# A change to a kernel

A Trainium2 kernel in Tile for eight cores. Each change is traced through the code before it is run; then its result is given, and at the end why.

## The inputs

From the reference program:

~~~python
D_MODEL = 1024
BATCH = 1
SEQ = 512
DEPTH = 1
M_HEADS = 4
M_V_WIDTH = 2 * D_MODEL
M_QK_WIDTH = D_MODEL
M_DV = M_V_WIDTH // M_HEADS
M_DK = M_QK_WIDTH // M_HEADS
M_CHUNK = 128
CONV_K = 4
A_HEADS = D_MODEL // 128
A_DH = 64
A_QK_WIDTH = A_HEADS * 2 * A_DH
A_V_WIDTH = A_HEADS * 2 * A_DH
Q_BLOCK = 128
REL_BUCKETS = 32
REL_MAX_DIST = 128
EPS = 1e-6
SPLITS = (M_QK_WIDTH, M_QK_WIDTH, M_V_WIDTH, M_V_WIDTH, M_V_WIDTH, M_HEADS, M_HEADS,
          A_QK_WIDTH, A_QK_WIDTH, A_V_WIDTH, A_V_WIDTH, D_MODEL, D_MODEL)
N_IN = 3 * M_QK_WIDTH - M_QK_WIDTH + 3 * M_V_WIDTH + 2 * M_HEADS + 2 * A_QK_WIDTH + 2 * A_V_WIDTH + 2 * D_MODEL
kernel_name = "hybrid_mlstm_diffattn_gated_block"
_drawn_inputs = setup_float32
def setup_float32(seed: int = 0) -> dict:
    key = jax.random.key(0)
    ks = jax.random.split(key, 24)
    nrm = jax.random.normal
    f32 = jnp.float32
    x = nrm(ks[0], (BATCH, SEQ, D_MODEL), f32)
    c = nrm(ks[1], (BATCH, D_MODEL), f32)
    norm_g = 1.0 + 0.05 * nrm(ks[2], (DEPTH, D_MODEL), f32)
    w_ada = 0.5 * D_MODEL ** -0.5 * nrm(ks[3], (DEPTH, D_MODEL, 3 * D_MODEL), f32)
    b_ada = 0.02 * nrm(ks[4], (DEPTH, 3 * D_MODEL), f32)
    w_in = D_MODEL ** -0.5 * nrm(ks[5], (DEPTH, D_MODEL, N_IN), f32)
    b_i = 0.1 * nrm(ks[6], (DEPTH, M_HEADS), f32)
    b_f = jnp.linspace(3.0, 6.0, M_HEADS, dtype=f32)[None] + 0.1 * nrm(ks[7], (DEPTH, M_HEADS), f32)
    b_if = jnp.concatenate([b_i, b_f], axis=-1)
    conv_w = CONV_K ** -0.5 * nrm(ks[8], (DEPTH, CONV_K, 2 * M_QK_WIDTH), f32)
    conv_b = 0.02 * nrm(ks[9], (DEPTH, 2 * M_QK_WIDTH), f32)
    mnorm_g = 1.0 + 0.05 * nrm(ks[10], (DEPTH, M_V_WIDTH), f32)
    w_proj_m = M_V_WIDTH ** -0.5 * nrm(ks[11], (DEPTH, M_V_WIDTH, D_MODEL), f32)
    lam_q1 = 0.1 * nrm(ks[12], (DEPTH, A_DH), f32)
    lam_k1 = 0.1 * nrm(ks[13], (DEPTH, A_DH), f32)
    lam_q2 = 0.1 * nrm(ks[14], (DEPTH, A_DH), f32)
    lam_k2 = 0.1 * nrm(ks[15], (DEPTH, A_DH), f32)
    anorm_g = 1.0 + 0.05 * nrm(ks[16], (DEPTH, A_V_WIDTH), f32)
    w_proj_a = A_V_WIDTH ** -0.5 * nrm(ks[17], (DEPTH, A_V_WIDTH, D_MODEL), f32)
    w_out = D_MODEL ** -0.5 * nrm(ks[18], (DEPTH, D_MODEL, D_MODEL), f32)
    rel_bias = 0.5 * nrm(ks[19], (REL_BUCKETS, A_HEADS), f32)
    final_g = 1.0 + 0.05 * nrm(ks[20], (D_MODEL,), f32)
    return {"x": x, "c": c, "norm_g": norm_g, "w_ada": w_ada, "b_ada": b_ada, "w_in": w_in,
            "b_if": b_if, "conv_w": conv_w, "conv_b": conv_b, "mnorm_g": mnorm_g, "w_proj_m": w_proj_m,
            "lam_q1": lam_q1, "lam_k1": lam_k1, "lam_q2": lam_q2, "lam_k2": lam_k2, "anorm_g": anorm_g,
            "w_proj_a": w_proj_a, "w_out": w_out, "rel_bias": rel_bias, "final_g": final_g}
def setup_float32(seed=0):
    import zlib
    import numpy as np
    out = dict(_drawn_inputs(seed))
    spreads = {}
    factors = {'norm_g': 5.159,
     'b_ada': 4.244,
     'conv_b': 186.133,
     'mnorm_g': 8.0,
     'lam_q1': 8.0,
     'lam_k1': 5.171,
     'lam_q2': 64.0,
     'lam_k2': 8.0,
     'anorm_g': 8.0,
     'rel_bias': 3.319}
    for name, (base, spread) in spreads.items():
        noise = np.random.default_rng([zlib.crc32(name.encode()), seed]).standard_normal(out[name].shape)
        drawn = base * np.exp(spread * noise) if base else spread * noise
        out[name] = __import__('jax').numpy.asarray(drawn.astype(out[name].dtype))
    for name, factor in factors.items():
        out[name] = (out[name] * factor).astype(out[name].dtype)
    return out
def setup_inputs():
    return {k: jnp.asarray(v).astype(jnp.bfloat16) for k, v in setup_float32(0).items()}
~~~

## The kernel

This version passes the check below.

~~~python
import math
import numpy as np
import concourse.bass as bass
from concourse import mybir
from concourse.kernels.custom_comms.operand import DstId, remote_transfer
from concourse.libnrt import PhysicalAddress, get_dma_mask_from_physical, logical_to_physical_core_id
BF = mybir.dt.bfloat16
F32 = mybir.dt.float32
I32 = mybir.dt.int32
ALU = mybir.AluOpType
ACT = mybir.ActivationFunctionType
AX = mybir.AxisListType
GROUPS = [list(range(8))]
EPS = 1e-6
BIG = 1e30
ALL8 = ("core_a", "core_b", "hbm")
def input_shard_spec():
    return {
        "w_ada": (None, None, ALL8),
        "b_ada": (None, ALL8),
        "mnorm_g": (None, ALL8),
        "anorm_g": (None, ALL8),
        "rel_bias": (None, ALL8),
    }
def _route(arm, rank):
    dst = arm.logical - arm.logical % 8 + rank
    phys = logical_to_physical_core_id(dst, arm.pa.node_id, trn_type="TRN2")
    return PhysicalAddress.from_phys(phys, arm.pa.node_id)
def _t5_bucket(n):
    max_exact = 16
    nf = np.maximum(n, 1).astype(np.float32)
    large = max_exact + (
        np.log(nf / np.float32(max_exact)) / np.float32(math.log(128 / max_exact)) * np.float32(16)
    ).astype(np.int32)
    large = np.minimum(large, 31)
    return np.where(n < max_exact, n, large)
def _const_pack():
    import ml_dtypes
    r = np.arange(128)
    ident = (r[:, None] == r[None, :]).astype(np.float32)
    anti = (r[:, None] == 127 - r[None, :]).astype(np.float32)
    tri = (r[:, None] <= r[None, :]).astype(np.float32)
    sel = ((r[:, None] % 32) == (r[None, :] % 32)).astype(np.float32) / 1024.0
    mask = np.where(r[:, None] > r[None, :], BIG, 0.0).astype(np.float32)
    pack = np.concatenate([ident, sel, anti, tri, mask], axis=1).astype(ml_dtypes.bfloat16)
    m = np.arange(640)
    rel = 511 - m
    oh = np.zeros((33, 640), np.float32)
    buck = _t5_bucket(np.maximum(rel, 0))
    for i in range(640):
        if rel[i] >= 0:
            oh[buck[i], i] = 1.0
        else:
            oh[32, i] = 1.0
    return pack, oh.astype(ml_dtypes.bfloat16)
def kernel(tc, ins, outs):
    nc = tc.nc
    pack_np, oh_np = _const_pack()
    pack_d = nc.inline_tensor(pack_np, name="cpack")
    oh_d = nc.inline_tensor(oh_np, name="onehot")
    pid = nc.sync.partition_id()
    hd = pid // 2
    pidv = nc.vector.partition_id()
    hdv = pidv // 2
    qoff = 256 * hd + 1024 * (pid % 2)
    chv = 2 * hdv + 8 * (pidv % 2)
    from contextlib import ExitStack
    with ExitStack() as st:
        P = st.enter_context(tc.tile_pool(name="sb", bufs=1))
        R2 = st.enter_context(tc.tile_pool(name="rot", bufs=2))
        PS = st.enter_context(tc.tile_pool(name="ps", bufs=1, space=bass.MemoryType.PSUM))
        ET = mybir.EngineType
        region = ExitStack()
        region.enter_context(tc.manual_schedule(engines={ET.PE, ET.Activation, ET.DVE, ET.SP}))
        DR = st.enter_context(tc.tile_pool(name="dr", bufs=1, space=bass.MemoryType.DRAM))
        def sb(shape, dt, name, tag=None):
            return P.tile(shape, dt, name=name, **({"tag": tag} if tag else {}))
        def pa(name):
            return PS.tile([128, 512], F32, name=name, tag="a", bufs=4)
        def pb(name):
            return PS.tile([128, 512], F32, name=name, tag="b", bufs=4)
        def bfv(t, b):
            return t[:].bitcast(BF).rearrange("p (b c) -> p b c", b=b)
        V, S, G, T = nc.vector, nc.scalar, nc.gpsimd, nc.tensor
        cp = sb([128, 640], BF, "cp")
        S.dma_start(out=cp[:, 0:256], in_=pack_d[:, 0:256])
        ident = cp[:, 0:128]
        anti = cp[:, 256:384]
        maskb = cp[:, 512:640]
        prm = sb([32, 128], BF, "prm")
        S.dma_start(out=prm[0:8, :], in_=ins["c"][0].rearrange("(r p) -> r p", p=128))
        ohs = sb([33, 640], BF, "ohs")
        tabc = sb([33, 1], BF, "tabc")
        V.memset(tabc[:], -BIG)
        xo = sb([64, 1024], BF, "xo")
        nc.sync.dma_start(out=xo[:], in_=ins["x"][0][bass.ds(64 * pid, 64), :])
        ada = sb([128, 8, 384], BF, "ada", "r6")
        adv = ins["w_ada"][0].rearrange("(k p) n -> p k n", p=128)
        S.dma_start(out=ada[:, 0:2, :], in_=adv[:, 0:2, :])
        S.dma_start(out=ada[:, 2:8, :], in_=adv[:, 2:8, :])
        nc.sync.dma_start(out=prm[8:16, :], in_=ins["norm_g"][0].rearrange("(r p) -> r p", p=128))
        nc.sync.dma_start(out=prm[16:19, :], in_=ins["b_ada"][0].rearrange("(r p) -> r p", p=128))
        xt = sb([128, 4, 1024], BF, "xt", "r8")
        xv = ins["x"][0].rearrange("(i p) n -> p i n", p=128)
        for i in range(4):
            nc.sync.dma_start(out=xt[:, i, :], in_=xv[:, i, :])
        ogs = [sb([128, 8, 256], BF, f"og{s}") for s in range(2)]
        for s in range(2):
            G.memset(ogs[s][0 : (64, 96)[s]], 0.0)
        warm = sb([128, 512], BF, "warm")
        V.memset(warm[:], 0.0)
        wt = sb([128, 1], F32, "wt")
        V.memset(wt[:], 0.0)
        S.activation(wt[:], wt[:], ACT.Exp)
        onesf = sb([128, 128], F32, "onesf")
        V.memset(onesf[:], 1.0)
        vext = sb([128, 4, 257], BF, "vext")
        V.memset(vext[:, :, 256:257], 1.0)
        raws = [sb([128, 515], BF, f"raw{f}") for f in range(2)]
        for f in range(2):
            V.memset(raws[f][:, 0:3], 0.0)
        zero4 = sb([128, 4], F32, "zero4")
        V.memset(zero4[:], 0.0)
        epsc = sb([128, 1], F32, "epsc")
        V.memset(epsc[:], EPS)
        lfp = sb([128, 4], F32, "lfp")
        V.memset(lfp[:, 0:1], 0.0)
        scr = sb([1, 16], F32, "scr")
        V.memset(scr[:, bass.ds(chv, 2)], 0.0)
        idf = sb([128, 128], F32, "idf")
        V.tensor_copy(idf[:], ident)
        self_ = sb([128, 128], F32, "self")
        V.tensor_copy(self_[:], cp[:, 128:256])
        def dummies(n, name):
            t = pb("warm" + name)
            for i in range(n):
                T.matmul(t[:], lhsT=warm[:, 0:128], rhs=warm[:], start=True, stop=True)
        def rsqrt(out, x, n, name, p=128, fill=()):
            fill = list(fill)
            def gap():
                if fill:
                    fill.pop(0)()
            y = R2.tile([p, n], F32, name="rq_y" + name, tag="rqy" + name)
            t = R2.tile([p, n], F32, name="rq_t" + name, tag="rqt" + name)
            xh = R2.tile([p, n], F32, name="rq_x" + name, tag="rqx" + name)
            V.tensor_scalar(y[:].bitcast(I32), x.bitcast(I32), -0.5, 1597463007.0, ALU.mult, ALU.add)
            V.tensor_scalar_mul(xh[:], x, -0.5)
            for it in range(2):
                if n == 1:
                    V.tensor_scalar(t[:], y[:], y[:], xh[:], ALU.mult, ALU.mult)
                else:
                    V.tensor_mul(t[:], y[:], y[:])
                    gap()
                    V.tensor_mul(t[:], t[:], xh[:])
                gap()
                V.scalar_tensor_tensor(out if it == 1 else y[:], t[:], 1.5, y[:], ALU.add, ALU.mult)
                if it == 0:
                    gap()
            while fill:
                gap()
        def gather(out_ap, in_ap, stream, pattern, rearr=False):
            with tc.collective(replica_groups=GROUPS, shared_outs=[out_ap], sems=1, stream=stream) as cc:
                (recv,) = cc.sems
                kw = {"rearrange": pattern} if rearr else {"repeat": pattern}
                inc = cc.remote_dma_broadcast_einops(out_ap, in_ap, remote_sem=recv, **kw)
                cc.wait_inc(recv, inc, acquire=[out_ap])
        dummies(7, "0")
        p = pb("prmt")
        T.transpose(bfv(p, 1)[:, 0, 0:8], prm[0:8, :], ident[0:8, 0:8])
        cc0 = sb([128, 8], F32, "cc0")
        V.tensor_copy(cc0[:], bfv(p, 1)[:, 0, 0:8])
        ch = sb([128, 8], F32, "ch")
        V.tensor_scalar_mul(ch[:], cc0[:], 0.5)
        th = sb([128, 8], F32, "cth")
        S.activation(th[:], cc0[:], ACT.Tanh, scale=0.5)
        xss = sb([64, 2], F32, "xss")
        j0 = R2.tile([64, 512], BF, name="jx0", tag="junk")
        S.activation(j0[:], xo[:, 0:512], ACT.Square, scale=1.0 / 32, accum_out=xss[:, 0:1])
        j1 = R2.tile([64, 512], BF, name="jx1", tag="junkv")
        V.scalar_tensor_tensor(
            j1[:], xo[:, 512:1024], 1.0 / 1024, xo[:, 512:1024], ALU.mult, ALU.mult, accum_out=xss[:, 1:2]
        )
        cact = sb([128, 8], F32, "cact")
        V.scalar_tensor_tensor(cact[:], th[:], 1.0, ch[:], ALU.add, ALU.mult)
        chl = sb([128, 8, 2], BF, "chl")
        V.tensor_copy(chl[:, :, 0], cact[:])
        xr = sb([64, 1], F32, "xr")
        V.tensor_scalar(xr[:], xss[:, 0:1], xss[:, 1:2], EPS, ALU.add, ALU.add)
        V.tensor_sub(chl[:, :, 1], cact[:], chl[:, :, 0])
        dummies(2, "a")
        mpk = sb([128, 67], F32, "mpk")
        rsqrt(xr[:], xr[:], 1, "x", p=64)
        p = pb("modp")
        for q in range(4):
            for j in range(3):
                c0 = 8 * j + 2 * q
                for k in range(2 * q, 2 * q + 2):
                    T.matmul(
                        p[:, c0 : c0 + 2],
                        lhsT=ada[:, k, 128 * j : 128 * j + 128],
                        rhs=chl[:, k, :],
                        start=k == 2 * q,
                        stop=k == 2 * q + 1,
                    )
            if q < 3:
                dummies(1, f"m{q}")
        pp = pb("prmt2")
        T.transpose(bfv(pp, 1)[:, 0, 0:19], prm[0:19, :], ident[0:19, 0:19])
        pc = sb([128, 19], F32, "pc")
        V.tensor_copy(pc[:], bfv(pp, 1)[:, 0, 0:19])
        msum = sb([128, 3], F32, "msum")
        V.reduce_sum(msum[:], p[:, 0:24].rearrange("p (j q) -> p j q", j=3), axis=AX.X)
        V.tensor_add(mpk[:, 64:67], msum[:], pc[:, 16:19])
        rrp = pb("rrp")
        T.matmul(rrp[:, 0:64], lhsT=xr[:].to_broadcast([64, 128]), rhs=idf[0:64, 0:64], start=True, stop=True)
        V.tensor_copy(mpk[:, 0:64], rrp[:, 0:64])
        modg = sb([128, 8, 67], F32, "modg")
        gather(modg[:], mpk[:], "mod", "R p f -> S p R f")
        rrep = modg[:, :, 0:64]
        wA = sb([128, 8, 1024], BF, "wA", "r16b")
        w_qk, w_qa, w_ka, w_vg = wA[:, :, 0:256], wA[:, :, 256:384], wA[:, :, 384:512], wA[:, :, 512:904]
        V.tensor_copy(w_vg[0:1, 0, 0:1], mpk[0:1, 64:65])
        xT = [pa(f"xT{i}") for i in range(4)]
        for i in range(4):
            for k in range(8):
                T.transpose(
                    bfv(xT[k // 2], 2)[:, k % 2, 128 * i : 128 * i + 128],
                    xt[:, i, 128 * k : 128 * k + 128],
                    ident,
                )
        dummies(3, "1")
        win = ins["w_in"][0].rearrange("(k p) n -> p k n", p=128)
        def wload(tile_ap, off, width, k0=0, k1=8):
            nc.sync.dma_start(out=tile_ap, in_=win[:, k0:k1, bass.ds(off, width)])
        wload(w_vg[:, 0:4, 0:256], 2048 + 256 * pid, 256, 0, 4)
        wload(w_vg[:, 0:4, 256:384], 10248 + 128 * pid, 128, 0, 4)
        nc.sync.dma_start(out=w_vg[:, :, 384:392], in_=win[:, :, 8192:8200])
        wload(w_vg[:, 4:8, 0:256], 2048 + 256 * pid, 256, 4, 8)
        wload(w_vg[:, 4:8, 256:384], 10248 + 128 * pid, 128, 4, 8)
        bif = sb([128, 8], BF, "bif")
        prm2 = sb([83, 128], BF, "prm2")
        rrow = sb([1, 640], BF, "rrow")
        TT = sb([128, 512], BF, "TT")
        lams = sb([128, 4, 64], BF, "lams")
        def lamload(i, n):
            nc.sync.dma_start(out=lams[:, i, :], in_=ins[n][0].partition_broadcast(128))
        wload(w_qk[:, 0:4, :], qoff, 256, 0, 4)
        nc.sync.dma_start(out=bif[:], in_=ins["b_if"][0].partition_broadcast(128))
        nc.sync.dma_start(out=tabc[0:32, :], in_=ins["rel_bias"][:, :])
        wload(w_qk[:, 4:8, :], qoff, 256, 4, 8)
        nc.sync.dma_start(out=ohs[:], in_=oh_d[:, :])
        nc.sync.dma_start(out=prm2[0:64, :], in_=ins["conv_w"][0].rearrange("t (r p) -> (t r) p", p=128))
        lamload(0, "lam_q1")
        wload(w_qa, 8200 + 128 * pid, 128)
        nc.sync.dma_start(out=prm2[64:80, :], in_=ins["conv_b"][0].rearrange("(r p) -> r p", p=128))
        nc.sync.dma_start(out=prm2[80:82, :], in_=ins["mnorm_g"][0].rearrange("(r p) -> r p", p=128))
        lamload(1, "lam_k1")
        wload(w_ka, 9224 + 128 * pid, 128)
        nc.sync.dma_start(out=prm2[82:83, :], in_=ins["anorm_g"][0].rearrange("(r p) -> r p", p=128))
        lamload(2, "lam_q2")
        nc.sync.dma_start(out=cp[:, 256:640], in_=pack_d[:, 256:640])
        lamload(3, "lam_k2")
        mod = sb([128, 24], F32, "mod")
        Acol = sb([128, 8], F32, "Acol")
        xrt = sb([128, 8, 512], F32, "xrt", "r16")
        hT = sb([128, 8, 512], BF, "hT")
        def xscale(k, r0, r1):
            V.tensor_mul(
                xrt[:, k, 64 * r0 : 64 * r1].rearrange("p (r t) -> p r t", t=64),
                bfv(xT[k // 2], 2)[:, k % 2, 64 * r0 : 64 * r1].rearrange("p (r t) -> p r t", t=64),
                rrep[:, r0:r1, :],
            )
        def hact(k, sl):
            return S.activation(
                hT[:, k, sl], xrt[:, k, sl], ACT.Identity, bias=mod[:, k : k + 1], scale=Acol[:, k : k + 1]
            )
        V.tensor_copy(mod[:].rearrange("p (r j) -> p r j", r=8), modg[:, :, 64:67])
        xscale(0, 0, 4)
        V.scalar_tensor_tensor(Acol[:], mod[:, 8:16], 1.0, pc[:, 8:16], ALU.add, ALU.mult)
        hact(0, slice(0, 256))
        xscale(0, 4, 8)
        hact(0, slice(256, 512))
        gb = sb([128, 8], BF, "gb")
        for k in range(1, 8):
            xscale(k, 0, 8)
            if k == 4:
                V.tensor_scalar_mul(gb[:], mod[:, 16:24], 0.5)
            if k in (1, 4, 7):
                lastv = V.tensor_scalar(
                    hT[:, k, :], xrt[:, k, :], Acol[:, k : k + 1], mod[:, k : k + 1], ALU.mult, ALU.add
                )
            else:
                lasts = hact(k, slice(0, 512))
        def proj_feat(w, c0, name):
            ps = pa(name)
            for k in range(8):
                T.matmul(ps[:], lhsT=w[:, k, c0 : c0 + 128], rhs=hT[:, k, :], start=k == 0, stop=k == 7)
            return ps
        def proj_tok(w, n, i, name):
            ps = pa(name)
            for k in range(8):
                T.matmul(
                    ps[:, 0:n],
                    lhsT=hT[:, k, 128 * i : 128 * i + 128],
                    rhs=w[:, k, 0:n],
                    start=k == 0,
                    stop=k == 7,
                )
            return ps
        vps = [pb(f"v{i}") for i in range(4)]
        def vmm(k, part, tiles):
            sl = (slice(0, 256), slice(256, 392))[part]
            for i in tiles:
                mm = T.matmul(
                    vps[i][:, sl],
                    lhsT=hT[:, k, 128 * i : 128 * i + 128],
                    rhs=w_vg[:, k, sl],
                    start=k == 0 and part == 0,
                    stop=k == 7,
                    skip_group_check=True,
                )
            return mm
        vmm(0, 0, (0, 1))
        vmm(0, 0, (2, 3))
        vmm(1, 0, range(4))
        vmm(0, 1, range(4))
        vmm(1, 1, range(4))
        grep = sb([128, 1024], BF, "grep")
        def gate_row(h):
            p = pa(f"grp{h}")
            for j in range(4):
                T.matmul(
                    p[:, 128 * j : 128 * j + 128],
                    lhsT=gb[:, 4 * h + j : 4 * h + j + 1].to_broadcast([128, 128]),
                    rhs=ident,
                    start=True,
                    stop=True,
                )
            S.copy(grep[:, 512 * h : 512 * h + 512], p[:])
        for k in range(2, 7):
            for part in range(2):
                vmm(k, part, range(4))
            if k in (4, 5):
                gate_row(k - 4)
        for i in range(4):
            for part in range(2):
                lastm = vmm(7, part, (i,))
        vas = sb([128, 4, 128], BF, "vas")
        gts = sb([128, 4, 8], F32, "gts")
        region.close()
        region.enter_context(tc.manual_schedule(engines={ET.PE, ET.Activation, ET.DVE, ET.SP}))
        region.enter_context(tc.issue_after(lasts.ins))
        region.enter_context(tc.issue_after(lastv.ins))
        region.enter_context(tc.issue_after(lastm.ins))
        for i in range(4):
            V.tensor_add(gts[:, i, :], vps[i][:, 384:392], bif[:])
        fi = sb([128, 4], F32, "fi")
        V.tensor_copy(fi[:], gts[:, :, bass.ds(hdv + 4, 1)].rearrange("p a b -> p (a b)"))
        fa = sb([128, 4], F32, "fa")
        V.scalar_tensor_tensor(fa[:], fi[:], -1.0, fi[:], ALU.mult, ALU.min)
        ii = sb([128, 4], F32, "ii")
        V.tensor_copy(ii[:], gts[:, :, bass.ds(hdv, 1)].rearrange("p a b -> p (a b)"))
        fe = sb([128, 4], F32, "fe")
        S.activation(fe[:], fa[:], ACT.Exp)
        f1 = sb([128, 4], F32, "f1")
        f2 = sb([128, 4], F32, "f2")
        fy = sb([128, 4], F32, "fy")
        fx = sb([128, 4], F32, "fx")
        lf = sb([128, 4], F32, "lf")
        V.tensor_scalar(f1[:], fe[:], 3.0, 6.0, ALU.mult, ALU.add)
        V.scalar_tensor_tensor(f2[:], fe[:], 6.0, fe[:], ALU.add, ALU.mult)
        V.tensor_mul(f1[:], f1[:], fe[:])
        V.tensor_scalar_add(f2[:], f2[:], 6.0)
        for i in range(4):
            S.copy(vext[:, i, 0:256], vps[i][:, 0:256])
            S.copy(vas[:, i, :], vps[i][:, 256:384])
        qaT = sb([128, 512], BF, "qaT")
        kaT = sb([128, 512], BF, "kaT")
        ps = proj_feat(w_qk, 0, "qk0")
        V.tensor_copy(raws[0][:, 3:515], ps[:])
        V.reciprocal(f2[:], f2[:])
        for c0 in (0, 320):
            p = pa("rp")
            T.matmul(p[0:1, 0:320], lhsT=tabc[:], rhs=ohs[:, c0 : c0 + 320], start=True, stop=True)
            S.copy(rrow[:, c0 : c0 + 320], p[0:1, 0:320])
        wG = sb([128, 8, 384], BF, "wG", "r6")
        wload(wG[:, :, 0:128], 11272 + 128 * pid, 128)
        w_o = sb([128, 8, 256], BF, "w_o")
        wload(w_o[:], 4096 + 256 * pid, 256)
        wload(wG[:, :, 128:256], 13320 + 128 * pid, 128)
        w_z = sb([128, 8, 256], BF, "w_z")
        wload(w_z[:], 6144 + 256 * pid, 256)
        rra = rrow[:]
        nc.sync.dma_start(out=TT[:], in_=bass.AP(tensor=rra.tensor, offset=rra.offset, ap=[[640, 1], [1, 128], [1, 512]]))
        wload(wG[:, :, 256:384], 12296 + 128 * pid, 128)
        wpv = ins["w_proj_m"][0].rearrange("(r f p) n -> p f r n", f=2, p=128)
        def bulk1(t, v, q):
            nc.sync.dma_start(out=t[:, 2 * q : 2 * q + 2, :], in_=v[:, 2 * q : 2 * q + 2, :])
        w_pm = [sb([128, 8, 1024], BF, f"w_pm{f}", "r16" if f == 0 else None) for f in range(2)]
        for q in range(3):
            bulk1(w_pm[0], wpv[:, 0], q)
        p = pb("prm2t")
        T.transpose(bfv(p, 1)[:, 0, 0:83], prm2[:, :], ident[0:83, 0:83])
        p2 = sb([128, 83], F32, "p2")
        V.tensor_copy(p2[:], bfv(p, 1)[:, 0, 0:83])
        cw = sb([128, 4, 2], F32, "cw")
        cwv = p2[:, 0:64].rearrange("p (t r) -> p t r", t=4)
        V.tensor_scalar_mul(cw[:], cwv[:, :, bass.ds(chv, 2)], 0.5)
        cb = sb([128, 2], F32, "cb")
        V.tensor_scalar_mul(cb[:], p2[:, bass.ds(chv + 64, 2)], 0.5)
        trif = sb([128, 128], F32, "trif")
        gcol = sb([128, 3], F32, "gcol")
        V.tensor_mul(fy[:], f1[:], f2[:])
        qkown = sb([128, 2, 512], BF, "qkown")
        qkx = sb([128, 2, 2, 512], BF, "qkx")
        accs = [R2.tile([128, 512], F32, name=f"cacc{f}", tag="cacc") for f in range(2)]
        def conv0(f):
            S.activation(
                accs[f][:], raws[f][:, 0:512], ACT.Identity, bias=cb[:, f : f + 1], scale=cw[:, 0, f : f + 1]
            )
        def convj(f, j):
            V.scalar_tensor_tensor(
                accs[f][:], raws[f][:, j : j + 512], cw[:, j, f : f + 1], accs[f][:], ALU.mult, ALU.add
            )
        def conv_silu(f):
            tq = R2.tile([128, 512], BF, name="tq", tag="tq")
            S.activation(tq[:], accs[f][:], ACT.Tanh)
            return V.scalar_tensor_tensor(qkown[:, f, :], tq[:], 1.0, accs[f][:], ALU.add, ALU.mult)
        conv0(0)
        S.activation(fx[:], fy[:], ACT.Exp)
        convj(0, 1)
        V.scalar_tensor_tensor(f2[:], fe[:], 1.0, fx[:], ALU.add, ALU.add)
        V.scalar_tensor_tensor(f1[:], fe[:], 1.0, fx[:], ALU.add, ALU.subtract)
        convj(0, 2)
        V.reciprocal(f2[:], f2[:])
        convj(0, 3)
        V.scalar_tensor_tensor(f1[:], f1[:], 2.0, f2[:], ALU.mult, ALU.mult)
        ps = proj_feat(w_qk, 128, "qk1")
        S.copy(raws[1][:, 3:515], ps[:])
        conv0(1)
        V.tensor_copy(trif[:], cp[:, 384:512])
        convj(1, 1)
        V.tensor_add(fy[:], fy[:], f1[:])
        conv_silu(0)
        convj(1, 2)
        V.scalar_tensor_tensor(lf[:], fi[:], 0.0, fy[:], ALU.min, ALU.subtract)
        convj(1, 3)
        V.tensor_tensor_scan(lfp[:, 1:4], lf[:, 0:3], zero4[:, 0:3], 0.0, ALU.add, ALU.add)
        ps = proj_feat(w_qa, 0, "qa")
        S.mul(qaT[:], ps[:], 0.125)
        nlam = sb([128, 1], F32, "nlam")
        lj = sb([128, 2, 64], F32, "lj")
        ls = sb([128, 2], F32, "ls")
        le = sb([128, 2], F32, "le")
        for i in range(2):
            V.tensor_mul(lj[:, i, :], lams[:, 2 * i, :], lams[:, 2 * i + 1, :])
        V.reduce_sum(ls[:], lj[:], axis=AX.X)
        V.tensor_scalar_mul(gcol[:, 0:2], p2[:, 80:82], 0.5)
        V.tensor_scalar_mul(gcol[:, 2:3], p2[:, 82:83], 0.5 * 0.8)
        lastc = conv_silu(1)
        ps = proj_feat(w_ka, 0, "ka")
        S.activation(le[:], ls[:], ACT.Exp)
        lastk = S.copy(kaT[:], ps[:])
        pls = {}
        def bias(i):
            W = 128 * (i + 1)
            pls[i] = [(pa if i == 0 else pb)(f"L{i}{m}") for m in range(2)]
            for m in range(2):
                T.matmul(pls[i][m][:, 0:W], lhsT=anti, rhs=TT[:, 384 - 128 * i : 512], start=True, stop=False)
        Fp = pa("Fp")
        arp = pa("arep")
        zap = pa("za")
        za = sb([128, 4, 128], BF, "za")
        def zamm(i):
            for k in range(8):
                T.matmul(
                    zap[:, 128 * i : 128 * i + 128],
                    lhsT=hT[:, k, 128 * i : 128 * i + 128],
                    rhs=wG[:, k, 0:128],
                    start=k == 0,
                    stop=k == 7,
                )
        zamm(0)
        zamm(1)
        T.matmul(Fp[:, 0:4], lhsT=trif[:], rhs=lf[:], start=True, stop=False)
        T.matmul(Fp[:, 0:4], lhsT=onesf[:], rhs=lfp[:], start=False, stop=True)
        zamm(2)
        zamm(3)
        bias(3)
        V.scalar_tensor_tensor(nlam[:], le[:, 1:2], -(0.8 - 0.6), le[:, 0:1], ALU.add, ALU.subtract)
        Fc = sb([128, 4], F32, "Fc")
        tza = sb([128, 512], BF, "tza")
        S.activation(tza[:], zap[:], ACT.Tanh, scale=0.5)
        ac = sb([128, 4], F32, "ac")
        V.tensor_copy(Fc[:], Fp[:, 0:4])
        V.tensor_sub(ac[:], ii[:], Fc[:])
        ahl = sb([128, 4, 2], BF, "ahl")
        V.tensor_copy(ahl[:, :, 0], ac[:])
        V.tensor_sub(ahl[:, :, 1], ac[:], ahl[:, :, 0])
        nm = sb([128, 4, 2], F32, "nm")
        ll = sb([128, 4, 2], F32, "ll")
        rl = sb([128, 4, 2], F32, "rl")
        dgs, pts = {}, {}
        def logits(i):
            W = 128 * (i + 1)
            pl = pls[i]
            for m in range(2):
                T.matmul(
                    pl[m][:, 0:W],
                    lhsT=qaT[64 * m : 64 * m + 64, 128 * i : 128 * i + 128],
                    rhs=kaT[64 * m : 64 * m + 64, 0:W],
                    start=False,
                    stop=True,
                )
        def combine(i):
            W = 128 * (i + 1)
            V.reciprocal(rl[:, i, :], ll[:, i, :])
            cc_ = R2.tile([128, 1], F32, name="cc_", tag="cc_")
            V.scalar_tensor_tensor(cc_[:], ll[:, i, 0:1], rl[:, i, 1:2], nlam[:], ALU.mult, ALU.mult)
            dg = sb([128, 128], BF, f"dg{i}")
            V.tensor_scalar_mul(dg[:], ident, cc_[:])
            dgs[i] = dg
        aT = sb([128, 4, 4, 128], BF, "aT")
        def atrans(i):
            tp = pb(f"at{i}")
            for kb in range(i + 1):
                for m, r in ((0, ident), (1, dgs[i][:])):
                    T.matmul(
                        tp[:, 128 * kb : 128 * kb + 128],
                        lhsT=pts[i, m][:, 128 * kb : 128 * kb + 128],
                        rhs=r,
                        start=m == 0,
                        stop=m == 1,
                    )
            W = 128 * (i + 1)
            S.copy(aT[:, i, 0 : i + 1, :].rearrange("p a b -> p (a b)"), tp[:, 0:W])
        bulk1(w_pm[0], wpv[:, 0], 3)
        w_pa = sb([128, 8, 1024], BF, "w_pa", "r16b")
        V.tensor_copy(w_pa[0:1, 0, 0:1], qkown[0:1, 1, 0:1])
        for q in range(4):
            bulk1(w_pa, ins["w_proj_a"][0].rearrange("(k p) n -> p k n", p=128), q)
        for q in range(4):
            bulk1(w_pm[1], wpv[:, 1], q)
        w_out = sb([128, 8, 1024], BF, "w_out")
        wov = ins["w_out"][0].rearrange("(k p) n -> p k n", p=128)
        fg = sb([128, 256], BF, "fg")
        for q in range(4):
            nc.sync.dma_start(
                out=fg[32 * q : 32 * q + 32, :],
                in_=ins["final_g"][256 * q : 256 * q + 256].partition_broadcast(32),
            )
        region.close()
        with tc.collective(replica_groups=GROUPS, shared_outs=[qkx[:]], sems=1, stream="qk") as cc:
            (recv,) = cc.sems
            for arm in tc.SwitchCoreId([ET.Pool], n=256):
                rank = arm.logical % 8
                sends = []
                for to, mask in ((rank ^ 1, 0x00FF), (rank, 0xFF00)):
                    dst = _route(arm, to)
                    sends.append(
                        remote_transfer(
                            dst_ids=[DstId(rid=dst.rid, pnc=dst.pnc)],
                            dma_engine_mask=mask,
                            remote_sem=recv.sem,
                            src=qkown[:].rearrange("p f t -> p (f t)"),
                            dst=qkx[:, rank % 2].rearrange("p f t -> p (f t)"),
                        )
                    )
                cc.remote_dma_fused(sends)
            cc.wait_inc(recv, 16, acquire=[qkx[:]])
        region.enter_context(tc.manual_schedule(engines={ET.PE, ET.Activation, ET.DVE, ET.SP}))
        Pm, last, Es = [], {}, {}
        M = sb([128, 512], F32, "M")
        Md = sb([128, 4, 128], F32, "Md")
        def reduce(i, m):
            V.reduce_max(nm[:, i, m : m + 1], pls[i][m][:, 0 : 128 * (i + 1)], axis=AX.X, negate=True)
        def expo(i, m):
            pt = sb([128, 128 * (i + 1)], BF, f"pt{i}{m}")
            S.activation(
                pt[:],
                pls[i][m][:, 0 : 128 * (i + 1)],
                ACT.Exp,
                bias=nm[:, i, m : m + 1],
                accum_out=ll[:, i, m : m + 1],
            )
            pts[i, m] = pt
        def Erest(j):
            if j not in Es:
                Es[j] = R2.tile([128, 512], BF, name="E", tag="E")
            if j < 3:
                last["E"] = S.activation(
                    Es[j][:, 128 : 512 - 128 * j], M[:, 128 * (j + 1) : 512], ACT.Exp, bias=ac[:, j : j + 1], scale=-1.0
                )
        def Ediag(j):
            last["E"] = S.activation(Es[j][:, 0:128], Md[:, j, :], ACT.Exp, bias=ac[:, j : j + 1], scale=-1.0)
        Sp = {}
        def score(j):
            Sp[j] = ps = pa(f"S{j}")
            W = 512 - 128 * j
            for kk in range(2):
                T.matmul(
                    ps[:, 0:W],
                    lhsT=qkx[:, 1, kk, 128 * j : 128 * j + 128],
                    rhs=qkx[:, 0, kk, 128 * j : 512],
                    start=kk == 0,
                    stop=kk == 1,
                )
        def pmul(j):
            W = 512 - 128 * j
            o = sb([128, W], BF, f"P{j}")
            last["P"] = V.scalar_tensor_tensor(o[:], Sp[j][:, 0:W], 1.0 / 16, Es[j][:, 0:W], ALU.mult, ALU.mult)
            Pm.append(o)
        to = sb([128, 4, 256], BF, "to")
        op_ = {}
        def oproj(i):
            if i % 2 == 0:
                op_[i // 2] = pa(f"o{i}")
            c0 = 256 * (i % 2)
            for k in range(8):
                T.matmul(
                    op_[i // 2][:, c0 : c0 + 256],
                    lhsT=hT[:, k, 128 * i : 128 * i + 128],
                    rhs=w_o[:, k, 0:256],
                    start=k == 0,
                    stop=k == 7,
                )
        def otanh(n):
            S.activation(to[:, 2 * n : 2 * n + 2, :].rearrange("p a b -> p (a b)"), op_[n][:], ACT.Tanh, scale=0.5)
        hr = [sb([128, 8, 64], BF, f"hr{f}") for f in range(3)]
        hown = [sb([128, 8, 64], BF, f"hown{f}") for f in range(3)]
        def share(f, src, dst, name):
            gather(dst[:], src[:], name, "R P S F -> S P R F", rearr=True)
        zs = sb([128, 4, 256], BF, "zs")
        zev = {}
        def zproj(i):
            ps = proj_tok(w_z, 256, i, f"z{i}")
            tz = R2.tile([128, 256], BF, name="tz", tag="tz")
            S.activation(tz[:], ps[:, 0:256], ACT.Tanh, scale=0.5)
            zev[i] = lambda: V.scalar_tensor_tensor(zs[:, i, :], tz[:], 1.0, ps[:, 0:256], ALU.add, ALU.mult)
        l2e = sb([128, 4], F32, "l2e")
        mc = sb([128, 4], F32, "mc")
        em = sb([128, 4], F32, "em")
        jm = [R2.tile([128, 128], F32, name="jm", tag="jm") for i in range(4)]
        def mdiag(i):
            V.scalar_tensor_tensor(
                jm[i][:], M[:, 128 * i : 128 * i + 128], 1.0, idf[:], ALU.mult, ALU.mult, accum_out=mc[:, i : i + 1]
            )
        logits(3)
        for i in range(4):
            for j in range(2):
                T.matmul(
                    arp[:, 128 * i : 128 * i + 128],
                    lhsT=ahl[:, i, j : j + 1].to_broadcast([128, 128]),
                    rhs=ident,
                    start=j == 0,
                    stop=j == 1,
                )
        bias(2)
        logits(2)
        oproj(0)
        for m in range(2):
            reduce(3, m)
            expo(3, m)
        reduce(2, 0)
        expo(2, 0)
        V.tensor_tensor_scan(M[:], arp[:], warm[:], 0.0, ALU.max, ALU.max)
        for i in range(4):
            G.tensor_add(Md[:, i, :], M[:, 128 * i : 128 * i + 128], maskb)
        Erest(0)
        reduce(2, 1)
        expo(2, 1)
        V.scalar_tensor_tensor(za[:].rearrange("p a b -> p (a b)"), tza[:], 1.0, zap[:], ALU.add, ALU.mult)
        combine(3)
        oproj(1)
        otanh(0)
        bias(1)
        bias(0)
        logits(1)
        logits(0)
        Ediag(0)
        for i in (1, 0):
            for m in range(2):
                reduce(i, m)
                expo(i, m)
        combine(2)
        oproj(2)
        atrans(3)
        score(0)
        oproj(3)
        pmul(0)
        combine(1)
        combine(0)
        Erest(1)
        Ediag(1)
        atrans(2)
        score(1)
        pmul(1)
        otanh(1)
        atrans(1)
        score(2)
        Erest(2)
        Ediag(2)
        for i in range(4):
            mdiag(i)
        pmul(2)
        atrans(0)
        zproj(0)
        Erest(3)
        Ediag(3)
        ao = pb("ao")
        for i in (3, 2, 1, 0):
            for kb in range(i + 1):
                T.matmul(
                    ao[:, 128 * i : 128 * i + 128], lhsT=aT[:, i, kb, :], rhs=vas[:, kb, :], start=kb == 0, stop=kb == i
                )
        score(3)
        pmul(3)
        V.scalar_tensor_tensor(l2e[:], ll[:, :, 0], EPS, ll[:, :, 0], ALU.mult, ALU.mult)
        V.tensor_add(mc[:], mc[:], Fc[:])
        S.activation(em[:], mc[:], ACT.Exp, scale=-1.0)
        zev[0]()
        tgr = [sb([128, 8, 64], BF, f"tgr{n}") for n in "am"]
        def gate(n, c0):
            ps = pb("g" + "am"[n])
            for k in range(8):
                T.matmul(ps[:], lhsT=wG[:, k, c0 : c0 + 128], rhs=hT[:, k, :], start=k == 0, stop=k == 7)
            t = sb([128, 8, 64], BF, "tg" + "am"[n])
            S.activation(t[:].rearrange("p r t -> p (r t)"), ps[:], ACT.Tanh, scale=0.5)
            share(0, t, tgr[n], "g" + "am"[n])
        tgt = [sb([128, 2, 256], BF, f"tgt{n}") for n in "am"]
        def gate_rows(n):
            tp = pb("gt" + "am"[n])
            for s in range(2):
                for j in range(2):
                    for q in range(4):
                        c0 = 256 * s + 128 * j
                        T.transpose(
                            tp[:].bitcast(BF)[32 * q : 32 * q + 32, c0 : c0 + 128],
                            tgr[n][:, 2 * q + j, 32 * s : 32 * s + 32],
                            ident,
                            tile_position=(0, 32 * q),
                        )
            S.copy(tgt[n][:].rearrange("p s c -> p (s c)"), tp[:].bitcast(BF)[:, 0:512])
        up = sb([128, 4, 256], BF, "up")
        def zmul(i):
            V.tensor_mul(zs[:, i, :], zs[:, i, :], up[:, i, :])
        uss = sb([128, 4], F32, "uss")
        dn = sb([128, 4], F32, "dn")
        region.close()
        region.enter_context(tc.manual_schedule(engines={ET.PE, ET.Activation, ET.DVE, ET.SP}))
        pn = [pa(f"n{i}") for i in range(4)]
        for i in range(4):
            for j in range(i + 1):
                T.matmul(
                    pn[i][:, 0:257],
                    lhsT=Pm[j][:, 128 * (i - j) : 128 * (i - j) + 128],
                    rhs=vext[:, j, :],
                    start=j == 0,
                    stop=j == i,
                )
        oss = sb([128, 4], F32, "oss")
        with tc.issue_after(last["E"].ins):
            for i in range(4):
                jk = R2.tile([128, 128], BF, name="jk2", tag="junk")
                S.activation(jk[:], ao[:, 128 * i : 128 * i + 128], ACT.Square, accum_out=oss[:, i : i + 1])
        def ugate(i):
            V.scalar_tensor_tensor(up[:, i, :], to[:, i, :], 1.0, pn[i][:, 0:256], ALU.add, ALU.mult)
            jk = R2.tile([128, 256], BF, name="jk", tag="junk")
            S.activation(jk[:], up[:, i, :], ACT.Square, accum_out=uss[:, i : i + 1])
        def den(i, part):
            if part == 0:
                V.tensor_scalar(dn[:, i : i + 1], pn[i][:, 256:257], -1.0, em[:, i : i + 1], ALU.mult, ALU.max)
            else:
                V.tensor_max(dn[:, i : i + 1], dn[:, i : i + 1], pn[i][:, 256:257])
        with tc.issue_after(last["P"].ins):
            ugate(0)
        ugate(1)
        r2 = sb([128, 4], F32, "r2")
        V.scalar_tensor_tensor(r2[:], oss[:], 1.0 / 128, l2e[:], ALU.mult, ALU.add)
        rsqrt(
            r2[:],
            r2[:],
            4,
            "s",
            fill=[lambda: ugate(2), lambda: ugate(3)] + [lambda i=i, q=q: den(i, q) for q in range(2) for i in range(4)],
        )
        V.tensor_copy(w_out[0:1, 0, 0:1], uss[0:1, 3:4])
        bulk1(w_out, wov, 0)
        V.tensor_scalar_min(dn[:], dn[:], 1e18)
        d2e = sb([128, 4], F32, "d2e")
        V.scalar_tensor_tensor(d2e[:], dn[:], 4 * EPS, dn[:], ALU.mult, ALU.mult)
        wa = sb([128, 4, 128], BF, "wa")
        for i in range(4):
            V.scalar_tensor_tensor(
                wa[:, i, :], ao[:, 128 * i : 128 * i + 128], r2[:, i : i + 1], za[:, i, :], ALU.mult, ALU.mult
            )
        V.tensor_copy(w_out[0:1, 2, 0:1], wa[0:1, 3, 0:1])
        for q in range(1, 3):
            bulk1(w_out, wov, q)
        ssg = sb([128, 8, 4], F32, "ssg")
        gather(ssg[:], uss[:], "ss", "R p f -> S p R f")
        gate(0, 128)
        zproj(1)
        tp = pb("hat")
        for i in range(4):
            T.transpose(bfv(tp, 8)[:, i, :], wa[:, i, :], ident)
        S.mul(hown[2][:].rearrange("p r t -> p (r t)"), tp[:].bitcast(BF)[:, 0:512], gcol[:, 2:3])
        share(2, hown[2], hr[2], "h2")
        zproj(2)
        zproj(3)
        gate(1, 256)
        sst = sb([128, 4], F32, "sst")
        sc = sb([128, 4], F32, "sc")
        dsc = sb([128, 4, 128], BF, "dsc")
        for h in range(2):
            V.scalar_tensor_tensor(
                sst[:],
                ssg[:, bass.ds(2 * hdv + h, 1), :].rearrange("p a b -> p (a b)"),
                1.0 / 512,
                d2e[:] if h == 0 else sst[:],
                ALU.mult,
                ALU.add,
            )
        fills = [lambda: zmul(0)]
        for i in (1, 2):
            fills += [zev[i], lambda i=i: zmul(i)]
        rsqrt(sc[:], sst[:], 4, "s", fill=fills)
        for i in range(4):
            V.tensor_scalar_mul(dsc[:, i, :], ident, sc[:, i : i + 1])
        def wscale(k):
            V.tensor_mul(w_out[:, k, :], w_out[:, k, :], grep[:])
        zev[3]()
        zmul(3)
        for f in range(2):
            tp = pb(f"hmt{f}")
            for i in range(4):
                T.matmul(
                    tp[:, 128 * i : 128 * i + 128],
                    lhsT=zs[:, i, 128 * f : 128 * f + 128],
                    rhs=dsc[:, i, :],
                    start=True,
                    stop=True,
                )
            S.mul(hown[f][:].rearrange("p r t -> p (r t)"), tp[:], gcol[:, f : f + 1])
            share(f, hown[f], hr[f], f"h{f}")
        S.dma_start(out=w_out[:, 6:8, :], in_=wov[:, 6:8, :])
        def tok_mm(ps, lhs, w, s, rs, start, stop):
            for r in rs:
                for q in range(4):
                    T.matmul(
                        ps[32 * q : 32 * q + 32, 0:256],
                        lhsT=lhs(r),
                        rhs=w[:, r, 256 * q : 256 * q + 256],
                        start=start and r == rs[0],
                        stop=stop and r == rs[-1],
                        skip_group_check=True,
                        tile_position=(0, 32 * q),
                    )
        R8 = list(range(8))
        def hsl(f, s):
            return lambda r: hr[f][:, r, 32 * s : 32 * s + 32]
        for k in range(6):
            wscale(k)
        psa = [pa(f"psa{s}") for s in range(2)]
        y12 = sb([128, 2, 2, 256], BF, "y12")
        for s in range(2):
            tok_mm(psa[s], hsl(2, s), w_pa, s, R8, True, True)
        gate_rows(0)
        S.activation(wt[:], wt[:], ACT.Abs_reciprocal_sqrt)
        for s in range(2):
            V.scalar_tensor_tensor(y12[:, s, 0, :], tgt[0][:, s, :], 1.0, psa[s][:, 0:256], ALU.add, ALU.mult)
        for k in range(6, 8):
            wscale(k)
        psm = [pa(f"psm{s}") for s in range(2)]
        yT = sb([128, 2, 2, 128], BF, "yT")
        def ymix(s):
            V.scalar_tensor_tensor(y12[:, s, 1, :], tgt[1][:, s, :], 1.0, psm[s][:, 0:256], ALU.add, ALU.mult)
        def ytrans(s):
            tp = pb(f"yTp{s}")
            for j in range(2):
                for b in range(2):
                    for c in range(4):
                        c0 = 128 * j + 32 * c
                        T.matmul(
                            tp[32 * c : 32 * c + 32, 128 * j : 128 * j + 128],
                            lhsT=y12[:, s, b, c0 : c0 + 32],
                            rhs=ident,
                            start=b == 0,
                            stop=b == 1,
                            skip_group_check=True,
                            tile_position=(0, 32 * c),
                        )
            S.copy(yT[:, s, :, :].rearrange("p j t -> p (j t)"), tp[:, 0:256])
        ops, fsp = {}, {}
        fss = sb([128, 2], F32, "fss")
        oo = [sb([128, 256], BF, f"oo{s}") for s in range(2)]
        ov = outs[0][0].rearrange("(r s t) (q n) -> s q t r n", t=32, s=2, q=4)
        ogb = [sb([128, 8, 256], BF, f"ogb{s}", t) for s, t in enumerate(("r8", "r6"))]
        near = (64, 96)
        def collect(s):
            hi = slice(near[s], 128)
            los = [slice(a, a + 32) for a in range(0, near[s], 32)]
            outs_ = [ogb[s][hi]] + [ogs[s][lo] for lo in los]
            with tc.collective(replica_groups=GROUPS, shared_outs=outs_, sems=1 + len(los), stream=f"out{s}") as cc:
                rb, *recvs = cc.sems
                for arm in tc.SwitchCoreId([ET.Pool], n=256):
                    rank = arm.logical % 8
                    dst = _route(arm, 0)
                    def mask(r):
                        return get_dma_mask_from_physical(_route(arm, r).phys, dst.phys)
                    for lo, recv in zip(los, recvs):
                        cc.remote_dma_fused(
                            [
                                remote_transfer(
                                    dst_ids=[DstId(rid=dst.rid, pnc=dst.pnc)],
                                    dma_engine_mask=mask(rank),
                                    remote_sem=recv.sem,
                                    src=oo[s][lo],
                                    dst=ogs[s][lo, rank, :],
                                )
                            ]
                        )
                    inc = cc.remote_dma_broadcast_einops(
                        ogb[s][hi], oo[s][hi], remote_sem=rb, repeat="R p f -> S p R f"
                    )
                    cc.wait_inc(rb, inc, acquire=[ogb[s][hi]])
                    if rank == 0:
                        for lo, recv in zip(los, recvs):
                            cc.wait_inc(recv, sum(mask(r).bit_count() for r in range(8)), acquire=[ogs[s][lo]])
        def residual(s):
            ops[s] = pa(f"ops{s}")
            for q in range(4):
                T.matmul(
                    ops[s][32 * q : 32 * q + 32, 0:256],
                    lhsT=ident[0:64, 32 * s : 32 * s + 32],
                    rhs=xo[:, 256 * q : 256 * q + 256],
                    start=True,
                    stop=False,
                    skip_group_check=True,
                    tile_position=(0, 32 * q),
                )
        def outmm(s, g0, g1):
            for g in range(g0, g1):
                j, q0 = divmod(g, 4)
                for q in range(4):
                    T.matmul(
                        ops[s][32 * q : 32 * q + 32, 0:256],
                        lhsT=yT[:, s, j, 32 * q0 : 32 * q0 + 32],
                        rhs=w_out[:, 2 * q0 + j, 256 * q : 256 * q + 256],
                        start=False,
                        stop=g == 7,
                        skip_group_check=True,
                        tile_position=(0, 32 * q),
                    )
        def squares(s):
            jk = R2.tile([128, 256], BF, name="jk3", tag="junk")
            S.activation(jk[:], ops[s][:, 0:256], ACT.Square, accum_out=fss[:, s : s + 1])
            V.tensor_mul(og[:], ops[s][:, 0:256], fg[:])
        fr = sb([128, 2], F32, "fr")
        og = sb([128, 256], F32, "og")
        def fnorm(s):
            p = pb(f"fssp{s}")
            for c in range(4):
                T.matmul(
                    p[32 * c : 32 * c + 32, 0:1],
                    lhsT=self_[:, 32 * c : 32 * c + 32],
                    rhs=fss[:, s : s + 1],
                    start=True,
                    stop=True,
                    skip_group_check=True,
                    tile_position=(0, 32 * c),
                )
            S.activation(fr[:, s : s + 1], p[:, 0:1], ACT.Abs_reciprocal_sqrt, bias=epsc[:])
            V.tensor_scalar_mul(oo[s][:], og[:], fr[:, s : s + 1])
        tok_mm(psm[0], hsl(0, 0), w_pm[0], 0, R8, True, False)
        tok_mm(psm[1], hsl(0, 1), w_pm[0], 1, R8, True, False)
        gate_rows(1)
        tok_mm(psm[0], hsl(1, 0), w_pm[1], 0, R8, False, True)
        ymix(0)
        residual(0)
        tok_mm(psm[1], hsl(1, 1), w_pm[1], 1, R8[:4], False, False)
        ytrans(0)
        tok_mm(psm[1], hsl(1, 1), w_pm[1], 1, R8[4:], False, True)
        ymix(1)
        outmm(0, 0, 5)
        ytrans(1)
        outmm(0, 5, 8)
        residual(1)
        squares(0)
        outmm(1, 0, 2)
        fnorm(0)
        outmm(1, 2, 8)
        squares(1)
        fnorm(1)
        region.close()
        collect(0)
        collect(1)
        region.enter_context(tc.manual_schedule(engines={ET.Activation, ET.SP}))
        order = [(0, 0, 0), (0, 1, 1), (0, 2, 0), (0, 3, 1), (1, 0, 0), (1, 3, 1), (1, 1, 0), (1, 2, 1)]
        for s, q, e in order:
            (nc.sync, S)[e].dma_start(
                out=ov[s, q], in_=(ogs if 32 * q < near[s] else ogb)[s][32 * q : 32 * q + 32, :, :]
            )
        region.close()
~~~

## The check

Each version is built for the chip and then run in the instruction-level simulator with its race detector on. The run must end, and the outputs must be finite and agree with the reference within bounds. A version can fail by a data race, a semaphore race, a deadlock, NaN or inf, wrong values, a read of memory that it has not written, or a refusal by the build. The simulator fills memory that was never written with NaN and refuses most reads of bytes that still belong to an earlier tile. Tile gives a tile its slot at its first write; tiles of one tag take their slots in the order in which the code first writes them, while other ready work may be reordered; a deadlock over slots is found when the kernel is built.

## Change 1, to the kernel above

~~~diff
--- before.py
+++ after.py
@@ -896,13 +896,16 @@
         oo = [sb([128, 256], BF, f"oo{s}") for s in range(2)]
         ov = outs[0][0].rearrange("(r s t) (q n) -> s q t r n", t=32, s=2, q=4)
         ogb = [sb([128, 8, 256], BF, f"ogb{s}", t) for s, t in enumerate(("r8", "r6"))]
-        near = (64, 96)
+        near = (64, 128)
         def collect(s):
             hi = slice(near[s], 128)
             los = [slice(a, a + 32) for a in range(0, near[s], 32)]
-            outs_ = [ogb[s][hi]] + [ogs[s][lo] for lo in los]
-            with tc.collective(replica_groups=GROUPS, shared_outs=outs_, sems=1 + len(los), stream=f"out{s}") as cc:
-                rb, *recvs = cc.sems
+            far = near[s] < 128
+            outs_ = [ogs[s][lo] for lo in los] + [ogb[s][hi]] * far
+            with tc.collective(
+                replica_groups=GROUPS, shared_outs=outs_, sems=len(los) + far, stream=f"out{s}"
+            ) as cc:
+                recvs = cc.sems
                 for arm in tc.SwitchCoreId([ET.Pool], n=256):
                     rank = arm.logical % 8
                     dst = _route(arm, 0)
@@ -920,10 +923,12 @@
                                 )
                             ]
                         )
-                    inc = cc.remote_dma_broadcast_einops(
-                        ogb[s][hi], oo[s][hi], remote_sem=rb, repeat="R p f -> S p R f"
-                    )
-                    cc.wait_inc(rb, inc, acquire=[ogb[s][hi]])
+                    if far:
+                        rb = recvs[len(los)]
+                        inc = cc.remote_dma_broadcast_einops(
+                            ogb[s][hi], oo[s][hi], remote_sem=rb, repeat="R p f -> S p R f"
+                        )
+                        cc.wait_inc(rb, inc, acquire=[ogb[s][hi]])
                     if rank == 0:
                         for lo, recv in zip(los, recvs):
                             cc.wait_inc(recv, sum(mask(r).bit_count() for r in range(8)), acquire=[ogs[s][lo]])
@@ -996,7 +1001,7 @@
         collect(0)
         collect(1)
         region.enter_context(tc.manual_schedule(engines={ET.Activation, ET.SP}))
-        order = [(0, 0, 0), (0, 1, 1), (0, 2, 0), (0, 3, 1), (1, 0, 0), (1, 3, 1), (1, 1, 0), (1, 2, 1)]
+        order = [(0, 0, 0), (0, 1, 1), (0, 2, 0), (0, 3, 1), (1, 0, 0), (1, 1, 1), (1, 2, 0), (1, 3, 1)]
         for s, q, e in order:
             (nc.sync, S)[e].dma_start(
                 out=ov[s, q], in_=(ogs if 32 * q < near[s] else ogb)[s][32 * q : 32 * q + 32, :, :]
~~~

### Trace

1. The hunks, in order.
 - `near = (64, 96)` becomes `(64, 128)`. This moves the split between `ogs[1]` and `ogb[1]`. For s=1, `hi` becomes `slice(128, 128)` and `los` becomes four 32-partition slices.
 - `far = near[s] < 128` is new. `outs_` is reordered and includes `ogb[s][hi]` only if `far`. `sems` becomes `len(los) + far`, and `recvs = cc.sems` replaces `rb, *recvs`.
 - The broadcast into `ogb[s][hi]` and its `wait_inc` go under `if far:`, with `rb = recvs[len(los)]`.
 - `order` has its s=1 entries permuted between the SP and ACT queues. Through `32 * q < near[s]`, the source of (1, 3) moves from `ogb[1]` to `ogs[1]`.

2. Semaphore counts for s=0. `near[0]` is 64, so `los` is [0:32, 32:64] and `far` is True. `sems` = 2 + 1 = 3, as before, and `rb = recvs[2]`. The two loops `for lo, recv in zip(los, recvs)` stop at the shorter list and use `recvs[0]` and `recvs[1]`. The broadcast semaphore is therefore distinct from both row semaphores, and indexing has merely moved it from first to last. No semaphore is shared between two receive slices.

3. Semaphore counts for s=1. `los` = 0:32, 32:64, 64:96, 96:128, and `far` is False, so `sems` = 4 and each slice has its own semaphore. On rank 0 each wait is `sum(mask(r).bit_count() for r in range(8))`, matching eight senders that each use `dma_engine_mask=mask(rank)`. The new fourth slice follows the same formula as the other three, and its sends sit in the same loop. The number of increments and the waited value grow together.

4. Could a rank other than 0 hang in `collect(1)` now that the `rb` wait is gone? Those ranks issue four sends and, as to these slices, wait for nothing in the arm. The removed block held both the broadcast and its wait, so no increment is left unmatched and no wait lacks its increments. Rank 0 still waits for all four slices. No cycle appears in the printed lines.

5. The send addresses. `src=oo[s][lo]` with lo = 96:128 is [32, 256] bf16. `dst=ogs[s][lo, rank, :]` names partitions 96 to 127 of a [128, 8, 256] tile, row `rank`. The tile is allocated with all 128 partitions, so the access is in bounds. `oo[1]` is written whole by `V.tensor_scalar_mul(oo[s][:], og[:], fr[:, s : s + 1])` before `collect(1)`. On rank 0, ranks 0 to 7 fill rows 0 to 7 of that block, which covers it completely.

6. The expression `[ogb[s][hi]] * far`. For s=1 Python evaluates `ogb[1][slice(128, 128)]` before multiplying by False, so a zero-partition slice is formed and then dropped. Whether the tile's indexing tolerates an empty range is not printed, so no verdict rests on it. The list itself becomes empty, which is ordinary Python.

7. `ogb[1]` is otherwise unused for s=1: the only broadcast is under `if far:`, and the store picks `ogs` whenever `32 * q < 128`, which holds for q = 0 to 3. Its tag `r6` therefore gets no first write from this tile. The earlier holders, `ada` and `wG`, do not depend on that slot being handed on, so no slot wait arises.

8. The permuted `order`. Entries (1, 0) to (1, 3) alternate SP, ACT, SP, ACT, and every (s, q) pair appears exactly once. The destinations `ov[s, q]` are disjoint column blocks, so the queue change makes no overlapping writes. The Trainium skill's DMA page says DMAs issued from SP and ACT run on the same 16 engines and interleave; nothing here needs an order between them.

9. Who writes `ogs[1][96:128]` before the store (1, 3) reads it? The final stores stand outside any rank test, so every core runs `out=ov[s, q], in_=(ogs ...)[s][32 * q : 32 * q + 32, :, :]`. For s=1, q=3 that reads `ogs[1][96:128, :, :]` on all eight cores.
 - On rank 0 the eight remote sends write it, and the wait with `acquire=[ogs[s][lo]]` covers it.
 - On ranks 1 to 7 no remote send arrives, because `dst = _route(arm, 0)` sends every fused transfer to rank 0 only.
 The remaining candidate is the local initialisation near the top.

10. That initialisation is `G.memset(ogs[s][0 : (64, 96)[s]], 0.0)`. For s=0 it covers partitions 0 to 63, exactly the range read through `ogs[0]`. For s=1 it covers 0 to 95, which matched the old `near[1]` of 96. The diff leaves this line alone, and its constant is written out separately from `near`. Partitions 96 to 127 of `ogs[1]` are therefore outside the memset.

11. Could something else write these bytes on ranks 1 to 7? `ogs` is created with its own default tag in a pool of `bufs=1`, through `sb([128, 8, 256], BF, f"og{s}")`. Its names in the code are the memset, `collect`, and the final stores. Listing `ogs[1][96:128]` in `shared_outs` declares a region but moves no data there. In the former version the same 32 rows came from `ogb[1][96:128]`, which the broadcast filled on every core; that broadcast no longer runs for s=1.

12. The consequence on a middle rank, say 3. Stores (1, 0), (1, 1) and (1, 2) read memset zeros. Store (1, 3) reads 32 partitions × 8 × 256 bf16 that nothing has written, and 4096 bytes per partition go to the output. The simulator has NaN in such memory. `ogs` has no predecessor under its tag, so the evident nature is never-written bytes. For s=0 the same trace is clean: q = 0 and 1 come from memset rows, and q = 2 and 3 from the broadcast into `ogb[0][64:128]`.

13. Weighing. Semaphore pairing, bounds, queue order and the removed broadcast all close. The empty slice of `ogb[1]` is possible trouble but rests on an unseen rule. The unwritten `ogs[1][96:128]` on ranks 1 to 7 is certain on every schedule, because no write to it exists on those cores. The expected failure is a read of never-written memory by the last-quarter store. It would escape only if the outputs and reads of the other ranks went unchecked, which the zeroing of the old range makes unlikely.

Verdict before the run: it reads memory that it has not written, or goes out of bounds (chance of passing: 5 in 100).

### Result

The version read memory that it had not written, or went out of bounds.

~~~text
concourse.bass_interp.WorkerFailure: Worker process crashed during simulation: 2 (exit code 1), 3 (exit code 1), 5 (exit code 1), 6 (exit code 1), 7 (exit code 1), 8 (exit code 1)
Worker 2 raised RuntimeError: Attempt to read data for sbuf tensor og1_131 (id: 14) accessed memory that's uninitialized
(The other workers' errors are in this exception's `raised`, and on stderr.)
~~~

## Trying a fix

Steps 9 to 12 found this fault. The message's `og1_131` is `ogs[1]`: its partitions 96 to 127 escape the memset bound `(64, 96)[s]` and get no sends except on rank 0. The repair must initialise them wherever store (1, 3) reads them, so the bound follows `near`.

~~~diff
--- before.py
+++ after.py
@@ -107,5 +107,5 @@
         ogs = [sb([128, 8, 256], BF, f"og{s}") for s in range(2)]
         for s in range(2):
-            G.memset(ogs[s][0 : (64, 96)[s]], 0.0)
+            G.memset(ogs[s][0 : (64, 128)[s]], 0.0)
         warm = sb([128, 512], BF, "warm")
         V.memset(warm[:], 0.0)
~~~

The memset now writes all 128 partitions of `ogs[1]` on each core, so store (1, 3) reads zeros on ranks 1 to 7 and received rows on rank 0. The tile already spans these partitions, so no space or semaphore count changes. The fourth slice takes the same path as the three that passed. What remains is a fault hidden so far: a race on the fourth semaphore, or a check that wants that quarter filled on every core. Both look unlikely. Chance of passing: 91 in 100.

The patched version passed the check.

The run confirms the cure in the simulator: the fourth block of `ogs[1]` has a local writer on every core, and neither the fourth semaphore nor the new rows brought a second fault; the patched version was not run on a chip. Nothing of the change is given up. "the bound follows `near`" holds in value alone: `(64, 128)[s]` is still a separate literal, to be kept equal to `near` by hand.

## Why change 1 failed

A store that every core runs needs on every core a writer for all that it reads, and by `dst = _route(arm, 0)` the sends supply one to rank 0 alone. Before the change the broadcast into `ogb[1]` filled these rows everywhere. In the failing version nothing gives those bytes a value on ranks 1 to 7; whether anyone consumes the output of those ranks is not printed.

The trace in hindsight. The verdict before the run was right, and steps 9 to 11 decided it. Recounted and correct: semaphores 3 and 4, eight senders per block, 8 × 256 × 2 = 4096 bytes per partition.

Step 4 is loose in one statement: set against "wait for nothing in the arm", "Rank 0 still waits for all four slices" suggests that rank 0 executes a wait there. By default `cc.wait_inc` executes nothing in any arm; it makes later accesses of the acquired buffers wait, and after the join the largest arm's count applies. The join pads the other ranks' counts up to it, so their stores do not hang.

Step 6 left the empty slice of `ogb[1]` open; the runs settle it, since the build reached simulation and the patched version, which still forms that slice, passed.

To carry over. When a change moves rows from a buffer filled on every core to one that only one rank receives, check that some write, such as a local initialisation, covers the new rows on all the other cores that still store them, especially where its bound is a separate literal.
